# A change to a kernel

A Trainium2 kernel in raw Bass. Each change is traced through the code before it is run; then its result is given, and at the end why.

## The inputs

From the reference program:

~~~python
D_MODEL = 1024
BATCH = 1
SEQ = 512
DEPTH = 1
CHUNK = 64
BAND_CHUNKS = 9
ATTN_HEADS = 8
HEAD_DIM = 64
ATTN_WIDTH = ATTN_HEADS * HEAD_DIM
POOL_WINDOWS = (2, 4, 8, 16)
POOL_GROUPS = len(POOL_WINDOWS)
POOL_WIDTH = D_MODEL // 2
POOL_GROUP_DIM = POOL_WIDTH // POOL_GROUPS
MAX_REL_DIST = 256
N_REL = 2 * MAX_REL_DIST + 1
D_FF = 2816
CONV_WIDTH = 3
N_BRANCH = 2
IN_WIDTH = 3 * ATTN_WIDTH + POOL_WIDTH + N_BRANCH * D_MODEL
EPS = 1e-6
D_MIX = D_MODEL
D_PLE = 256
DA = D_MIX // 2
HA = 4
DA_V = DA // HA
DA_QK = DA_V // 2
DB = D_MIX - DA
HB = 16
DB_H = DB // HB
D_IN = 3 * DA + 3 * DB
GRID_W = 64
WIN_R = 8
WIN_C = 16
Q_COLS = 16
K_COLS = 32
ROPE_THETA = 10000.0
Q_BLOCK = 128
NEG = -1e30
N_GROUPS = 4
EXPERTS_PER_GROUP = 8
N_EXPERTS = N_GROUPS * EXPERTS_PER_GROUP
TOP_K = 2
D_EXPERT = 512
MOE_BLOCK = 128
_drawn_inputs = setup_inputs
def setup_inputs(seed=0):
    out = dict(first_inputs(seed))
    for name, value in second_inputs(seed + 1).items():
        if name != "x":
            out[name + "_2"] = value
    return out
def setup_inputs(seed=0):
    import zlib
    import numpy as np
    out = dict(_drawn_inputs(seed))
    spreads = {}
    factors = {'b_gate': 7.363,
     'rel_bias': 3.162,
     'conv_b': 3.314,
     'g_mix_2': 3.873,
     'g_qa_2': 4.955,
     'g_ka_2': 4.646,
     'lam_q1_2': 3.019,
     'g_sub_2': 5.012,
     'g_qb_2': 8.0,
     'g_kb_2': 8.0,
     'rpb_2': 5.716,
     'g_ffn_2': 3.219,
     'g_plg_2': 32.985,
     'g_ple_2': 35.725}
    for name, (base, spread) in spreads.items():
        noise = np.random.default_rng([zlib.crc32(name.encode()), seed]).standard_normal(out[name].shape)
        drawn = base * np.exp(spread * noise) if base else spread * noise
        out[name] = __import__('jax').numpy.asarray(drawn.astype(out[name].dtype))
    for name, factor in factors.items():
        out[name] = (out[name] * factor).astype(out[name].dtype)
    return out
~~~

## The kernel

This version passes the check below. Parts that the changes do not touch are left out, as marked.

~~~python
from collections import deque
from contextlib import ExitStack
import numpy as np
import concourse.bass as bass
from concourse import mybir
F32 = mybir.dt.float32
F32R = mybir.dt.float32r
I32 = mybir.dt.int32
ACT = mybir.ActivationFunctionType
ALU = mybir.AluOpType
AX = mybir.AxisListType.X
NTOK, D = 512, 1024
TT, KD = 4, 8
FF = 2816
UNIT = 2048
NS = 4
NSPLIT = 3
M_SZ = 42560
SPLIT0 = NS * UNIT
HT0 = SPLIT0 + NSPLIT * 2 * UNIT
R0 = HT0 + 8192
# ... lines 22 to 28 stand in the diff
EPS = 1e-6
NEG = -1e30
COLS = {}
_o = 0
for _n, _w in (("mix_pre", 8), ("ffn_pre", 8), ("mix2", 8), ("ffn2", 8), ("plg", 8), ("b_gate", 16),
               ("pool_scale", 4), ("conv_w", 132), ("conv_b", 44), ("g_sub", 1)):
    COLS[_n] = (_o, _w)
    _o += _w
NCOLS = _o
ROWS = {}
_o = 0
for _n, _w in (("qa", 64), ("ka", 64), ("qb", 32),
               ("kb", 32), ("lq1", 64), ("lk1", 64), ("lq2", 64), ("lk2", 64)):
    ROWS[_n] = (_o, _w)
    _o += _w
NROWS = _o
BIG = {"mix_post": 0, "ffn_post": 1024, "ple": 2048}
CST = {}
_o = 0
for _n, _w in (("ident", 128), ("tri", 128), ("ones", 128), ("iota", 64), ("thr", 8), ("cnt", 64),
               ("cos", 128), ("sin", 128)):
    CST[_n] = (_o, _w)
    _o += _w
NCST = _o
def ffn_order():
    steps = [([0, 1, 2], [0, 1])]
    for n in range(1, 5):
        steps.append(([2 * n + 1, 2 * n + 2], [2 * n, 2 * n + 1]))
    return steps + [([], [10])]
class Queue:
    def __init__(self, sem):
        self.sem, self.n, self.items, self.waited = sem, 0, [], {}
    def wait(self, *after):
        for t in after:
            if t is None:
                continue
            if isinstance(t, list):
                self.wait(*t)
                continue
            sem, v = t
            if self.waited.get(sem.name, 0) < v:
                self.waited[sem.name] = v
                self.items.append(lambda e, sem=sem, v=v: e.wait_ge(sem, v))
    def __call__(self, fn, *after, sig=True):
# ... lines 73 to 86 left out
class Ring:
    def __init__(self, bufs, after=None):
        self.free = deque((b, after) for b in bufs)
    def take(self):
        return self.free.popleft()
    def give(self, b, tok):
        self.free.append((b, tok))
def build(nc, x_d, wd, w1_d, w3_d, w2_d, cols_d, rows_d, cst_d, wr_d, wpg_d, pT_d, tb_d, nb_d, out_d):
    with ExitStack() as ctx:
# ... lines 96 to 99 left out
        X = sb("X", [128, TT, D])
# ... lines 101 to 107 left out
        nex_i = sb("nex_i", [1, 1], I32)
# ... lines 109 to 115 left out
        w_hi = [overlay(f"w_hi{i}", SPLIT0 + 2 * UNIT * i, UNIT) for i in range(NSPLIT)]
        w_lo = [overlay(f"w_lo{i}", SPLIT0 + 2 * UNIT * i + UNIT, UNIT) for i in range(NSPLIT)]
        AH, AL = overlay("AH", R0, NATILE, NTOK), overlay("AL", R0 + NATILE * NTOK, NATILE, NTOK)
        XSH, XSL = overlay("XSH", A0, TT, D), overlay("XSL", A0 + 4096, TT, D)
        S = overlay("S", A0 + 8192, TT, 4 * C)
        ST = [overlay(f"ST{i}", A0 + 10240 + 512 * i, NTOK) for i in range(6)]
        YH, YL = ([overlay(f"{n}{i}", A0 + 13312 + o + 2048 * i, D) for i in range(3)] for n, o in (("YH", 0), ("YL", 1024)))
        PH, PL = ([overlay(f"{n}{i}", A0 + 14336 + o + 4096 * i, UNIT) for i in range(2)]
                  for n, o in (("PH", 0), ("PL", UNIT)))
        OS = overlay("OS", A0 + 20704, TT, C)
        M = sb("M", [128, M_SZ])
# ... lines 127 to 146 left out
        def region(o, *shape):
            return mem(R0 + o, *shape)
        def area(o, *shape):
            return mem(A0 + o, *shape)
        s_pe, s_act, s_dve, s_pool, s_sp = (sem(n) for n in ("s_pe", "s_act", "s_dve", "s_pool", "s_sp"))
        pe, act, dve, pool, sp = Queue(s_pe), Queue(s_act), Queue(s_dve), Queue(s_pool), Queue(s_sp)
        engines = (pe, act, dve, pool)
# ... lines 154 to 159 left out
        banks = Ring(list(range(8)))
# ... lines 161 to 210 left out
        slots = [M[:, i * UNIT:(i + 1) * UNIT] for i in range(NS)]
        slot_sem = [sem(f"d_w{i}") for i in range(NS_MOE + NS_ONCE)]
        slot_n = [0] * (NS_MOE + NS_ONCE)
        slot_of = {}
        ready = {}
        free_slots = deque((i, None) for i in range(NS))
# ... lines 217 to 221 left out
        def issue():
            while free_slots and issued[0] < len(units):
# ... lines 224 to 226 left out
                dst = slots[i]
# ... lines 228 to 233 left out
        def W(key, k):
            n = where[key]
            return slots[slot_of[n]].rearrange("p (k n) -> p k n", k=k), ready[n]
        def Wdone(key, tok):
            if slot_of[where[key]] < NS_MOE:
# ... lines 239 to 241 left out
        def ahead():
            while split_free and to_split and split_limit[0] and where[to_split[0]] < issued[0]:
# ... lines 244 to 247 left out
                raw = slots[slot_of[n]]
                a = act(lambda e, i=i, raw=raw: e.activation(w_hi[i][:, :], raw, ACT.Copy), ready[n], tok)
                d = dve(lambda e, i=i, raw=raw: e.tensor_tensor(w_lo[i][:, :], raw, w_hi[i][:, :], ALU.subtract), a)
# ... lines 251 to 259 left out
        def allow(n, order, after=None):
# ... lines 261 to 265 left out
        for t in range(TT):
# ... lines 267 to 276 left out
        def rstd_of(ss, n, div, *after):
            ms, sq, r = stat(n), stat(n), stat(n)
            a = dve(lambda e: e.tensor_scalar(ms, ss, 1.0 / div, EPS, ALU.mult, ALU.add), *after)
            b = act(lambda e: e.activation(sq, ms, ACT.Sqrt), a)
            return r, dve(lambda e: e.reciprocal(r, sq), b)
        junk_r = Ring([junk[:, i, :] for i in range(4)])
# ... lines 283 to 298 left out
        def rstd_stages(src, div, *after):
# ... lines 300 to 302 left out
            a = dve(lambda e: e.tensor_tensor(ss, ss2[:, 0:1], ss2[:, 1:2], ALU.add), q)
            a = dve(lambda e: e.tensor_scalar(ms, ss, 1.0 / div, EPS, ALU.mult, ALU.add), a)
# ... lines 305 to 307 left out
            return r, dve(lambda e: e.reciprocal(r, sq), a)
        def norm_stages(t, gname, xt, xs, after, out, dst=None, y_r=None, keep=None, kept=None):
# ... lines 310 to 323 left out
            if keep is not None:
                c = act(lambda e: e.activation(keep[0][:, t, :], buf, ACT.Copy), a, after)
                own.append(pool(lambda e: e.tensor_tensor(keep[1][:, t, :], buf, keep[0][:, t, :], ALU.subtract), c))
# ... lines 327 to 330 left out
            for h in range(2):
                g = col(gname, 4 * h, 4).unsqueeze(2).to_broadcast([128, 4, 128])
# ... lines 333 to 347 left out
            for h, q in enumerate((pool, dve)):
                d = q(lambda e, h=h: e.tensor_tensor(HTL[places[h]], ys[h], HTH[places[h]], ALU.subtract), cs[h])
                y_r.give(ys[h].rearrange("p k n -> p (k n)"), d)
                out.append(d)
        def norm_to_T(gname, xt, xs, y_r):
            out = []
            staggered(norm_stages(t, gname, xt[t], xs, None, out, y_r=y_r) for t in range(TT))
            return out
        def gemm_T(key, nk, n0, src, after, b, bf, mcols=128):
# ... lines 357 to 379 left out
        def gemm3_tok(keys, after, t, b, bf, per_k=None, part=0):
# ... lines 381 to 391 left out
        def evac(dst, src, after, scale=None):
# ... lines 393 to 400 left out
        qT = region(0, 4, 512)
        kT = region(2048, 4, 512)
        V = region(4096, 4, 512)
        U = region(6144, 4, 528)
        attnT = region(8256, 4, 512)
        mixedT = region(10304, 4, 512)
        TB = [region(12352 + 512 * i, 512) for i in range(3)] + [mem(SPLIT0 + 512 * i, 512) for i in range(5)]
# ... lines 408 to 415 left out
        load(pool, "rows", rows[:, :], rows_d[:, 3072:3072 + NROWS].to_broadcast([128, NROWS]))
        def load_row(name, *after):
            o = BIG[name]
            load(pool, "row_" + name, rowb[:, :], rows_d[:, o:o + D].to_broadcast([128, D]), *after)
        load_row("mix_post")
        load(pool, "wr", wr[:, :, :], wr_d)
        xs_ring = Ring([region(8256 + 1024 * i, 1024) for i in range(3)])
        y_ring = Ring([region(11328 + 512 * i, 512) for i in range(2)])
        xt = [misc[f"x{t}"] for t in range(TT)]
        hT_t = norm_to_T("mix_pre", xt, xs_ring, y_ring)
# ... lines 426 to 438 left out
        for t in range(TT):
# ... lines 440 to 458 left out
        def pool_group(g):
            cur, cur_t = U[:, g, :], [u_t[g], zu]
            lo = 0
            for s in range(g + 1):
# ... lines 463 to 465 left out
                cur_t = [pool(lambda e, cur=cur, nxt=nxt, d=d, lo2=lo2: e.tensor_tensor(
                    nxt[:, lo2:528], cur[:, lo2:528], cur[:, lo2 - d:528 - d], ALU.add), cur_t, free1)]
# ... lines 468 to 473 left out
            sub = pool(lambda e: e.tensor_tensor(pl, pl, U[:, g, 16:528], ALU.subtract), fix)
# ... lines 475 to 483 left out
        sc_ring, P_ring, PT_ring = (Ring(r, free1) for r in (sc_r, P_r, PT_r))
# ... lines 485 to 488 left out
        def a0(i):
# ... lines 490 to 498 left out
            a = dve(lambda e: e.tensor_tensor_reduce(sc[:, 0:nk], bank[b][:, 0:nk], TB[h][:, 384 - 128 * qt:512], 1.0,
                                                     -3e38, ALU.add, ALU.max, mx), m, sf, misc[f"tb{h}"])
            banks.give(b, a)
            c = dve(lambda e: e.tensor_scalar(nm, mx, -1.0, None, ALU.mult), a)
            ex = act(lambda e: e.activation(P[:, 0:nk], sc[:, 0:nk], ACT.Exp, bias=nm, accum_out=rs), c, pf)
            sc_ring.give(sc, ex)
            r = dve(lambda e: e.reciprocal(rr, rs), ex)
# ... lines 506 to 546 left out
        MT = region(0, 8, 512)
        g_ring = Ring([region(4096 + 512 * i, 512) for i in range(8)], free2)
        allow(7 + 4 + 33 + 12, [0, 1], free2)
        mix_t, mt_t = [], []
        for n in range(8):
# ... lines 552 to 574 left out
            d = pool(lambda e, n=n, ga=ga, gb=gb: e.tensor_tensor(MT[:, n, :], ga, gb, ALU.add), ta, tb_, free2)
# ... lines 576 to 578 left out
        for n in range(8):
            c = act(lambda e, n=n: e.activation(HTH[:, n, :], MT[:, n, :], ACT.Copy), mix_t[n], mb)
            mt_t.append(dve(lambda e, n=n: e.tensor_tensor(HTL[:, n, :], MT[:, n, :], HTH[:, n, :], ALU.subtract), c))
        def residual_stages(halves, gname, tt, tmps, freed):
# ... lines 583 to 591 left out
            for h, q in enumerate((pool, dve)):
                hs = slice(h * 512, (h + 1) * 512)
                f.append(q(lambda e, hs=hs: e.tensor_tensor(X[:, tt, hs], X[:, tt, hs], tmp[:, hs], ALU.add), z))
# ... lines 595 to 597 left out
        tmp_ring = Ring([region(8256 + 1024 * i, 1024) for i in range(4)], mt_t)
        xs_ring = Ring([region(1024 * i, 1024) for i in range(4)], mt_t)
        y_ring = Ring([region(4096 + 512 * i, 512) for i in range(4)], mt_t)
        x_t, hT_t = [], []
        held = {}
        for h in range(2):
            for t in range(TT):
# ... lines 605 to 610 left out
        def mix_chain(t):
# ... lines 612 to 617 left out
            yield from norm_stages(t, "ffn_pre", f, xs_ring, m, hT_t, y_r=y_ring)
        staggered(mix_chain(t) for t in range(TT))
# ... lines 620 to 623 left out
        FACC = region(6144, 4, 1024)
        zv_ring = Ring([region(10240 + 512 * i, 512) for i in range(3)], free4)
        zg_ring = Ring([region(11776 + 512 * i, 512) for i in range(4)], free4)
        tile_ring = Ring(list(range(NATILE)), free4)
        facc_t = {(t, h): free4 for t in range(TT) for h in range(2)}
        def conv(b, m, z, zf, n):
            cw = [col("conv_w", i * 44 + n) for i in range(3)]
            a = act(lambda e: e.activation(z, bank[b][:, :], ACT.Identity, bias=col("conv_b", n), scale=cw[2]), m, zf)
            c = dve(lambda e: e.scalar_tensor_tensor(out=z[:, 2:512], in0=bank[b][:, 0:510], scalar=cw[0],
                                                     in1=z[:, 2:512], op0=ALU.mult, op1=ALU.add), a)
            d = dve(lambda e: e.scalar_tensor_tensor(out=z[:, 1:512], in0=bank[b][:, 0:511], scalar=cw[1],
                                                     in1=z[:, 1:512], op0=ALU.mult, op1=ALU.add), c)
# ... lines 636 to 639 left out
        def up(uu):
            for j in range(2):
# ... lines 642 to 657 left out
                lo = pool(lambda e, i=i, zg=zg: e.tensor_tensor(AL[:, i, :], zg, AH[:, i, :], ALU.subtract), hi)
# ... lines 659 to 661 left out
        def down(ds, first, last=False):
            tiles = [made.popleft() for _ in range(2 * len(ds))]
            for t in range(TT):
                for h in range(2):
# ... lines 666 to 679 left out
                    else:
                        f = dve(lambda e, dst=dst, b=b: e.tensor_tensor(dst, bank[b][:, :], dst, ALU.add), m,
# ... lines 682 to 696 left out
        tmp_ring = Ring([region(10240 + 1024 * i, 1024) for i in range(3)], last_lo[0])
        y_ring = Ring([region(4096 + 512 * i, 512) for i in range(4)], m)
        xs_ring = Ring([])
        def ffn_chain(t):
            fs = []
            for h in range(2):
                b, mt = held[t, h]
                dst = FACC[:, t, h * 512:(h + 1) * 512]
                fs.append(dve(lambda e, dst=dst, b=b: e.tensor_tensor(dst, bank[b][:, :], dst, ALU.add), mt, facc_t[t, h]))
                banks.give(b, fs[h])
            yield
            f = yield from residual_stages([(FACC[:, t, h * 512:(h + 1) * 512], fs[h]) for h in range(2)], "ffn_post", t,
                                           tmp_ring, lambda z: xs_ring.give(FACC[:, t, :], z))
            x_t.append(f)
            yield from norm_stages(t, "mix2", f, xs_ring, m, aT_t, y_r=y_ring)
        staggered(ffn_chain(t) for t in range(TT))
# ... lines 713 to 716 left out
        qaT, kaT = region(0, 4, 512), region(2048, 4, 512)
        qbT, kbT = region(4096, 4, 512), region(6144, 4, 512)
        Va = region(8192, 4, 512)
        sqr = Ring([region(10240 + 512 * i, 512) for i in range(2)], free6)
        qnr = Ring([region(11264 + 512 * i, 512) for i in range(5)], free6)
        t1r = Ring([region(6144 + 512 * i, 512) for i in range(2)], free6)
        t2r = Ring([region(7168 + 512 * i, 512) for i in range(2)], free6)
# ... lines 724 to 727 left out
        def qk_tok(unit, nh, gname, dstT, scale, rope, by_block=False):
            dh = 512 // nh
            outs = []
            def first(t):
# ... lines 732 to 736 left out
                c = dve(lambda e: e.tensor_reduce(ss, sq.rearrange("p (h d) -> p h d", h=nh), AX, ALU.add), a)
# ... lines 738 to 741 left out
                d = dve(lambda e: e.tensor_tensor(q3, bank[b][:, :].rearrange("p (h d) -> p h d", h=nh),
                                                  r.unsqueeze(2).to_broadcast([128, nh, dh]), ALU.mult), rt, qf)
                banks.give(b, d)
                g = row(gname).unsqueeze(1).to_broadcast([128, nh, dh])
                f = pool(lambda e: e.tensor_tensor(q3, q3, g, ALU.mult), d)
                if rope:
                    (t1, f1), (t2, f2) = t1r.take(), t2r.take()
                    co = con("cos")[:, t * 32:(t + 1) * 32].unsqueeze(1).to_broadcast([128, 16, 32])
                    si = con("sin")[:, t * 32:(t + 1) * 32].unsqueeze(1).to_broadcast([128, 16, 32])
# ... lines 751 to 754 left out
                    e1 = pool(lambda e: e.tensor_tensor(v4(qn, 0), v4(t1, 0), v4(t2, 1), ALU.subtract), c1, c2)
                    f = pool(lambda e: e.tensor_tensor(v4(qn, 1), v4(t1, 1), v4(t2, 0), ALU.add), e1)
# ... lines 757 to 781 left out
            for t in range(TT):
# ... lines 783 to 790 left out
        for t in range(TT):
# ... lines 792 to 799 left out
        sa, sb_ = (SPLIT0 + 2 * UNIT * split_of["in2", 10 + i][0] for i in range(2))
        sc = 3 * SPLIT0 + 6 * UNIT - sa - sb_
# ... lines 802 to 835 left out
        for i, (a_, b_) in enumerate((("lq1", "lk1"), ("lq2", "lk2"))):
            lp.append(dve(lambda e, i=i, a_=a_, b_=b_: e.tensor_tensor_reduce(
                lt[i], row(a_), row(b_), 1.0, 0.0, ALU.mult, ALU.add, lam[:, i:i + 1]), misc["rows"]))
        le = act(lambda e: e.activation(lam[:, 2:4], lam[:, 0:2], ACT.Exp), lp)
        lm0 = dve(lambda e: e.tensor_tensor(lam[:, 4:5], lam[:, 2:3], lam[:, 3:4], ALU.subtract), le)
        LAM0 = 0.8 - 0.6 * float(np.exp(0.0))
        lm = dve(lambda e: e.tensor_scalar(lam[:, 5:6], lam[:, 4:5], LAM0, None, ALU.add), lm0)
        OR = region(10240, 4, 512)
        wTr = Ring([region(12288 + 512 * i, 512) for i in range(3)], free7)
        e1r = Ring([mem(sb_ + 512 * i, 512) for i in range(4)], free7)
        e2r = Ring([mem(sb_ + 2048 + 512 * i, 512) for i in range(4)], free7)
        nb1 = mem(sc, 4, 3, 256)
        nbr = Ring([nb1], free7)
# ... lines 849 to 860 left out
        def d0(i):
# ... lines 862 to 871 left out
            E = [e1r.take(), e2r.take()]
            ex = []
            for s in range(2):
                a = dve(lambda e, s=s: e.tensor_reduce(nm[:, s:s + 1], bank[bs[s]][:, :], AX, ALU.max, negate=True), ms[s])
                x_ = act(lambda e, s=s: e.activation(E[s][0], bank[bs[s]][:, :], ACT.Exp, bias=nm[:, s:s + 1],
                                                     accum_out=rs[:, s:s + 1]), a, E[s][1])
                banks.give(bs[s], x_)
                ex.append(x_)
            r = dve(lambda e: e.reciprocal(rr[:, 0:2], rs), ex)
            l = dve(lambda e: e.tensor_tensor(rr[:, 2:3], rr[:, 1:2], lam[:, 5:6], ALU.mult), r, lm)
            t = dve(lambda e: e.tensor_scalar(E[1][0], E[1][0], rr[:, 2:3], None, ALU.mult), l)
            w = dve(lambda e: e.scalar_tensor_tensor(out=E[0][0], in0=E[0][0], scalar=rr[:, 0:1], in1=E[1][0],
                                                     op0=ALU.mult, op1=ALU.subtract), t)
            e2r.give(E[1][0], w)
            state[i] = (E[0][0], w)
        def d1(i):
# ... lines 888 to 893 left out
            wT, wf = wTr.take()
            ev = act(lambda e: e.activation(wT, bank[b][:, :], ACT.Copy), m, wf)
# ... lines 896 to 925 left out
        sqr = Ring([mem(sb_ + 512 * i, 512) for i in range(2)], free8)
        for t in range(TT):
# ... lines 928 to 931 left out
            c = dve(lambda e, ss=ss, sq=sq: e.tensor_reduce(ss, sq.rearrange("p (h d) -> p h d", h=4), AX, ALU.add), a)
            sqr.give(sq, c)
            r, rt = rstd_of(ss, 4, 128, c)
            d = dve(lambda e, o3=o3, r=r: e.tensor_tensor(o3, o3, r.unsqueeze(2).to_broadcast([128, 4, 128]), ALU.mult), rt)
# ... lines 936 to 942 left out
            f = dve(lambda e, place=place, src=src: e.scalar_tensor_tensor(
                out=HTL[place], in0=src, scalar=gs_, in1=HTH[place], op0=ALU.mult, op1=ALU.subtract), c)
# ... lines 945 to 947 left out
        allow(1, [i for i in range(NSPLIT) if SPLIT0 + 2 * UNIT * i == sb_], free8)
        nbr.give(region(0, 4, 3, 256), free8)
        nbs.append(nb_load(1))
        scr = Ring([region(8192, 4, 256), region(9216, 4, 256)], free8)
        Pr = Ring([region(3072, 4, 256), region(10240, 4, 256), region(11264, 4, 256)], free8)
        PTr = Ring([region(12288, 8, 128), mem(sc + 3072, 8, 128)], free8)
# ... lines 954 to 958 left out
        def n0(i):
# ... lines 960 to 966 left out
            for hh in range(4):
# ... lines 968 to 972 left out
                a = dve(lambda e, hh=hh, b=b: e.tensor_tensor_reduce(
                    scb[:, hh, :], bank[b][:, 0:256], nb[:, hh, jt, :], 1.0, -3e38,
                    ALU.add, ALU.max, mx[:, hh:hh + 1]), m, sf, nt)
# ... lines 976 to 978 left out
            for g in range(4):
                ex = act(lambda e, g=g: e.activation(P[:, g, :], scb[:, g, :], ACT.Exp, bias=nm[:, g:g + 1],
                                                     accum_out=rs[:, g:g + 1]), c, pf)
            scr.give(scb, ex)
            r = dve(lambda e: e.reciprocal(rr, rs), ex)
            d = dve(lambda e: e.tensor_tensor(P, P, rr.unsqueeze(2).to_broadcast([128, 4, 256]), ALU.mult), r)
# ... lines 985 to 991 left out
            PT, pf = PTr.take()
            evs = []
            for half in range(2):
                b, bf = banks.take()
                for g in range(4):
                    m = pe(lambda e, g=g, b=b, half=half: e.transpose(
                        bank[b][:, g * 128:(g + 1) * 128], P[:, g, half * 128:(half + 1) * 128], ident),
                        d, bf, sig=(g == 3))
                src = bank[b][:, :].rearrange("p (g q) -> p g q", g=4)
                ev = evac(PT[:, 4 * half:4 * half + 4, :], src, [m, pf])
                banks.give(b, ev)
                evs.append(ev)
            Pr.give(P, m)
            state[i] = (PT, evs)
        def n2(i):
            hg, j = items[i]
            PT, evs = state[i]
            if hg not in ob:
                ob[hg] = banks.take()
            b, bf = ob[hg]
            for half in range(2):
                for g in range(4):
                    m = pe(lambda e, g=g, half=half: e.matmul(
                        bank[b][32 * g:32 * g + 32, j * 128:(j + 1) * 128],
                        Vj[:, 2 * j + half, hg * 128 + 32 * g:hg * 128 + 32 * g + 32], PT[:, 4 * half + g, :],
                        start=(half == 0), stop=(half == 1), tile_position=(0, 32 * g)),
                        evs, bf, vj_t, sig=(g == 3 and half == 1))
            PTr.give(PT, m)
            if j == 3:
                for jj in range(4):
                    hi = catR[0][:, 4 + hg, :, 16 * jj:16 * jj + 16]
                    src = bank[b][:, jj * 128:(jj + 1) * 128].rearrange("p (r c) -> p r c", c=16)
                    c = act(lambda e, hi=hi, src=src: e.activation(hi, src, ACT.Copy), m)
                for jj in range(4):
                    hi, lo = (v[:, 4 + hg, :, 16 * jj:16 * jj + 16] for v in catR)
                    src = bank[b][:, jj * 128:(jj + 1) * 128].rearrange("p (r c) -> p r c", c=16)
                    o = dve(lambda e, hi=hi, lo=lo, src=src: e.tensor_tensor(lo, src, hi, ALU.subtract), c)
                banks.give(b, o)
                cat_t.append(o)
        for i in range(len(items) + 2):
            if i < len(items):
                n0(i)
            if i >= 2:
                n2(i - 2)
            if 1 <= i <= len(items):
# ... lines 1037 to 1043 stand in the diff
            banks.give(b, f)
            return f
        XNT = area(8192, 8, 512)
        xnT_t, xs_t = [], []
        bs = {}
        for h in range(2):
            bs[h] = [banks.take() for _ in range(TT)]
            ends = []
            for j in range(2):
                for t in range(TT):
                    m = gemm3_tok([("out2", 2 * h + j)], cat_t, t, *bs[h][t], part=j)
                    ends.append(m)
                split_done(("out2", 2 * h + j), m)
# ... lines 1057 to 1064 stand in the diff
            f = out2_add(1, t, bs[1][t][0], ends[4 + t])
            yield
            yield from norm_stages(t, "ffn2", [x_t[t], f], xs_ring, m, xnT_t, dst=XNT, keep=(XSH, XSL), kept=xs_t)
        staggered(out2_chain(t) for t in range(TT))
        route = area(26624, 1600)
        L = route[:, 0:144].rearrange("p (t n) -> p t n", t=4)
        RK = route[:, 144:272].rearrange("p (t e) -> p t e", t=4)
        W32 = route[:, 272:400].rearrange("p (t e) -> p t e", t=4)
        SEL = route[:, 400:528].rearrange("p (t e) -> p t e", t=4)
        ro = [528]
        def rt4(*shape):
            n = int(np.prod(shape))
            a = route[:, ro[0]:ro[0] + n]
            ro[0] += n
            if len(shape) == 2:
                a = a.rearrange("p (a b) -> p a b", a=shape[0])
            if len(shape) == 3:
                a = a.rearrange("p (a b c) -> p a b c", a=shape[0], b=shape[1])
            return a
        b, bf = banks.take()
        for k in range(KD):
            m = pe(lambda e, k=k, b=b: e.matmul(bank[b][0:36, :], wr[:, k, :], XNT[:, k, :], start=(k == 0),
                                                stop=(k == KD - 1)), xnT_t, bf, misc["wr"], sig=(k == KD - 1))
        LT = area(19456, 512)
        lt_ = act(lambda e, b=b: e.activation(LT[0:36, :], bank[b][0:36, :], ACT.Copy), m, xs_t)
        banks.give(b, lt_)
        b, bf = banks.take()
        for t in range(TT):
            m = pe(lambda e, t=t, b=b: e.transpose(bank[b][:, t * 36:(t + 1) * 36], LT[0:36, t * 128:(t + 1) * 128],
                                                   ident[0:36, 0:36]), lt_, bf, sig=(t == 3))
        lt_ = dve(lambda e, b=b: e.tensor_copy(route[:, 0:144], bank[b][:, 0:144]), m)
        banks.give(b, lt_)
        GL = L[:, :, 0:4]
        iota = con("iota")
        def first_max(src, n, after):
            mx, t, mn, oh = rt4(4), rt4(4, n), rt4(4), rt4(4, n)
            bc = lambda a: a.unsqueeze(2).to_broadcast([128, 4, n])
            a = dve(lambda e: e.tensor_reduce(mx, src, AX, ALU.max), after)
            c = dve(lambda e: e.tensor_tensor(t, src, bc(mx), ALU.is_equal), a)
            io = iota[:, 0:n].unsqueeze(1).to_broadcast([128, 4, n])
            d = dve(lambda e: e.scalar_tensor_tensor(out=t, in0=t, scalar=-100.0, in1=io, op0=ALU.mult, op1=ALU.add), c)
# ... lines 1106 to 1116 stand in the diff
                prod[:, t, :].rearrange("p (g e) -> p g e", g=4), L[:, t, 4:36].rearrange("p (g e) -> p g e", g=4),
                goh[:, t, :].unsqueeze(2).to_broadcast([128, 4, 8]), ALU.mult), gt)
        for t in range(TT):
            c = dve(lambda e, t=t: e.tensor_reduce(el[:, t, :], prod[:, t, :].rearrange("p (g e) -> p e g", g=4), AX,
                                                   ALU.add), a)
        m1, oh1, o1 = first_max(el, 8, c)
# ... lines 1123 to 1146 stand in the diff
        PRE = rt4(4, 32)
        pre_t = dve(lambda e: e.tensor_copy(PRE[:, 0, :], SEL[:, 0, :]), sel_t)
        for t in range(1, TT):
            pre_t = dve(lambda e, t=t: e.tensor_tensor(PRE[:, t, :], PRE[:, t - 1, :], SEL[:, t, :], ALU.add), pre_t)
        b, bf = banks.take()
        pe(lambda e, b=b: e.matmul(bank[b][:, 0:128], con("tri"), route[:, 400:528], start=True, stop=False), sel_t, bf,
           sig=False)
        pe(lambda e, b=b: e.matmul(bank[b][:, 32:128], con("ones"), PRE[:, 0:3, :].rearrange("p t e -> p (t e)"),
                                   start=False, stop=True), pre_t, sig=False)
        m = pe(lambda e, b=b: e.matmul(bank[b][:, 128:160], con("ones"), PRE[:, 3, :], start=True, stop=True))
        flat = lambda v: v.rearrange("p t e -> p (t e)")
        a = dve(lambda e, b=b: e.scalar_tensor_tensor(out=flat(RK), in0=bank[b][:, 0:128], scalar=1.0, in1=flat(SEL),
                                                      op0=ALU.add, op1=ALU.mult), m)
        mc, cm, nx = rt4(1), rt4(7), rt4(1)
        c = dve(lambda e, b=b: e.tensor_reduce(mc, bank[b][:, 128:160], AX, ALU.max), a)
        banks.give(b, c)
# ... lines 1163 to 1169 stand in the diff
        Sw_r = Ring([area(9216, 4, 4 * C)], free10)
        ST_r = Ring([v[:, :] for v in ST], free10)
        Y_r = Ring([(YH[i], YL[i]) for i in range(3)], free10)
        sg_r = Ring([area(19456 + 512 * i, 512) for i in range(2)], free10)
# ... lines 1174 to 1180 stand in the diff
                ib = iota.unsqueeze(1).to_broadcast([128, 4, C])
# ... lines 1182 to 1192 stand in the diff
                b, bf = banks.take()
                for kk in range(2):
                    k = 2 * kp + kk
                    for t in range(TT):
                        for i, v in enumerate((XSH, XSL)):
                            m = pe(lambda e, k=k, kk=kk, t=t, b=b, i=i, v=v: e.matmul(
                                bank[b][:, kk * 256:(kk + 1) * 256], v[:, t, k * 128:(k + 1) * 128], S[:, t, :],
                                start=(t == 0 and i == 0), stop=(t == 3 and i == 1)), a, bf, xs_t,
                                sig=(t == 3 and i == 1))
                for kk in range(2):
                    k = 2 * kp + kk
                    d = act(lambda e, k=k, kk=kk, b=b: e.activation(Xe[:, k, :], bank[b][:, kk * 256:(kk + 1) * 256],
                                                                    ACT.Copy, scale=col("ffn2", k)), m, xet_free[g % 2])
                banks.give(b, d)
                out.append(d)
            for q in range(2):
                b, bf = banks.take()
                for t in range(TT):
                    m2_ = pe(lambda e, t=t, q=q, b=b: e.transpose(bank[b][:, t * 128:(t + 1) * 128],
                                                                  Sw[:, t, q * 128:(q + 1) * 128], ident),
                             w_, bf, sig=(t == 3))
                T_, tf = ST_r.take()
                wc = stat()
                c = dve(lambda e, wc=wc, b=b: e.tensor_reduce(wc, bank[b][:, :], AX, ALU.add), m2_)
                d = dve(lambda e, T_=T_, b=b: e.tensor_scalar(T_, bank[b][:, :], 0.0, None, ALU.is_gt), m2_, tf)
                banks.give(b, d)
                swT[2 * g + q] = (T_, wc, d)
            s_free[0] = [m, w_]
            Sw_r.give(Sw, m2_)
            gath[g] = out
        hid = {}
        def hidden(p):
            Xe, xt_ = XET[(p // 2) % 2], gath[p // 2]
            o = (p % 2) * 2 * C
            ms = []
            for w in (1, 3):
                b, bf = banks.take()
                for kh in range(2):
                    us = [W(("e", w, 2 * p + s, kh), 4) for s in range(2)]
                    for k in range(4):
                        for s in range(2):
                            m = pe(lambda e, s=s, k=k, kh=kh, b=b, us=us: e.matmul(
                                bank[b][64 * s:64 * s + 64, :], Xe[:, 4 * kh + k, o + C * s:o + C * s + C],
                                us[s][0][:, k, :], start=(kh == 0 and k == 0), stop=(kh == 1 and k == 3)),
# ... lines 1237 to 1262 left out
        def second(p):
# ... lines 1264 to 1279 left out
            wc, wt_ = swT[p][1:]
            ev = []
            for h in range(2):
# ... lines 1283 to 1285 left out
                ev.append(dve(lambda e, h=h, place=place: e.scalar_tensor_tensor(
                    out=Y[1][place], in0=bank[bs[h][0]][:, :], scalar=wc, in1=Y[0][place], op0=ALU.mult,
                    op1=ALU.subtract), a))
                banks.give(bs[h][0], ev[h])
            ys[p] = (Y, ev)
        acc_t = {(t, h): [xs_t[t]] for t in range(TT) for h in range(2)}
        def scatter(ps):
            for t in range(TT):
                for h in range(2):
                    b, bf = banks.take()
                    for i, (p, q) in enumerate([(p, q) for p in ps for q in range(2)]):
                        last = i == 2 * len(ps) - 1
                        m = pe(lambda e, i=i, p=p, q=q, t=t, h=h, b=b, last=last: e.matmul(
                            bank[b][:, :], swT[p][0][:, t * 128:(t + 1) * 128], ys[p][0][q][:, h * 512:(h + 1) * 512],
                            start=(i == 0), stop=last), swT[p][2], ys[p][1], bf, sig=last)
                    dst = X[:, t, h * 512:(h + 1) * 512]
                    f = dve(lambda e, dst=dst, b=b: e.tensor_tensor(dst, bank[b][:, :], dst, ALU.add), m, acc_t[t, h])
                    banks.give(b, f)
                    acc_t[t, h] = f
            for p in ps:
                ST_r.give(swT[p][0], m)
                Y_r.give(ys[p][0], m)
        pT = area(8192, 2, 512)
        PN = area(22528, 4, 1024)
        pn_t = []
        def ple():
            w, wt = W(("ple", 0), 2)
            for t in range(TT):
                hs = []
                for h in range(2):
                    b, bf = banks.take()
                    for k in range(2):
                        m = pe(lambda e, k=k, t=t, h=h, b=b: e.matmul(
                            bank[b][:, :], pT[:, k, t * 128:(t + 1) * 128], w[:, k, h * 512:(h + 1) * 512],
                            start=(k == 0), stop=(k == 1)), wt, misc["pT"], bf, sig=(k == 1))
                    hs.append((bank[b][:, :], m, b))
                ss, s1 = stat(2), stat()
                q = sumsq(lambda i, hs=hs: hs[i][0], ss, hs[0][1], hs[1][1])
                a = dve(lambda e, s1=s1, ss=ss: e.tensor_tensor(s1, ss[:, 0:1], ss[:, 1:2], ALU.add), q)
                r, rt = rstd_of(s1, 1, D, a)
                for h in range(2):
                    z = dve(lambda e, h=h, t=t, hs=hs, r=r: e.scalar_tensor_tensor(
                        out=PN[:, t, h * 512:(h + 1) * 512], in0=hs[h][0], scalar=r,
                        in1=rowb[:, h * 512:(h + 1) * 512], op0=ALU.mult, op1=ALU.mult), rt, xet_free,
                        misc["row_ple"])
                    banks.give(hs[h][2], z)
                pn_t.append(z)
            Wdone(("ple", 0), m)
        gather(0)
        for p in range(NPAIR + 1):
            if p == NPAIR:
# ... lines 1337 to 1344 stand in the diff
                scatter([NPAIR - 2])
            if p >= 1:
                second(p - 1)
                if p % 2 and p >= 3:
                    scatter([p - 3, p - 2])
            if p < NPAIR:
                turn(p)
        scatter([NPAIR - 1])
        with nc.Block() as block:
            @block.sync
            def _(e):
                sp.run(e)
            @block.gpsimd
            def _(e):
                pool.run(e)
            @block.scalar
            def _(e):
                act.run(e)
            @block.vector
            def _(e):
                dve.run(e)
            @block.tensor
            def _(e):
                pe.run(e)
        for q in (pe, act, dve, pool, sp):
            q.items.clear()
        overflow(nc, ctx, sem, dict(nex_i=nex_i, w1=w1_d, w3=w3_d, w2=w2_d, area=area, X=X, XS=(XSH, XSL), S=OS, RK=RK,
                                    W32=W32, con=con, col=col, bank=bank, ident=ident))
        everything_done = everything()
        for q in engines:
            for s_, v_ in everything_done:
                q.waited[s_.name] = v_
        banks = Ring(list(range(8)))
        xs_ring = Ring([area(1024 * i, 1024) for i in range(3)])
        y_ring = Ring([area(4096 + 512 * i, 512) for i in range(4)])
        tmp_ring = Ring([area(26624 + 512 * i, 512) for i in range(3)])
        w_hi[:], w_lo[:] = PH, PL
        to_split.extend(("plg", i) for i in range(4))
        split_free.clear()
        split_free.extend((i, None) for i in range(2))
        split_limit[0] = 4
        hT_t = norm_to_T("plg", [None] * TT, xs_ring, y_ring)
        ahead()
        fin = []
        for n in range(4):
            wh, wl, wt = split_W(("plg", n), KD)
            cs = slice(n * 256, (n + 1) * 256)
            for t in range(TT):
# ... lines 1393 to 1399 left out
                if t == TT - 1:
# ... lines 1401 to 1406 left out
                f = dve(lambda e, cs=cs, t=t, tmp=tmp: e.tensor_tensor(
                    tmp[:, 256:512], tmp[:, 0:256], X[:, t, cs], ALU.add), z)
# ... lines 1409 to 1428 left out
def overflow(nc, ctx, sem, v):
    con, bank, ident, X, XS = v["con"], v["bank"], v["ident"], v["X"], v["XS"]
    reg = v["area"]
# ... lines 1432 to 1438 left out
    S, Sw = v["S"][:, :, :], reg(20960, 4, C)
# ... lines 1440 to 1449 left out
    n = nc.values_load(v["nex_i"][0:1, 0:1], min_val=0, max_val=NTOK // C - 1)
    with nc.If(n > 0):
        with nc.Fori(0, n):
# ... lines 1453 to 1460 left out
            with nc.Fori(0, NE) as ei:
# ... lines 1462 to 1466 left out
                a = dve(lambda e: e.tensor_scalar(cnt, cnt, 1.0, None, ALU.add), a)
                ohb = oh.unsqueeze(1).to_broadcast([128, 4, 32])
                for src, dst in ((v["RK"], rc), (v["W32"], wc)):
                    a = dve(lambda e, src=src: e.tensor_tensor(pr, src, ohb, ALU.mult), a)
                    a = dve(lambda e, dst=dst: e.tensor_reduce(dst, pr, AX, ALU.add), a)
                a = dve(lambda e: e.tensor_scalar(rc, rc, rnd, None, ALU.subtract), a)
                ib = iota.unsqueeze(1).to_broadcast([128, 4, C])
                a = dve(lambda e: e.tensor_tensor(S, ib, rc.unsqueeze(2).to_broadcast([128, 4, C]), ALU.is_equal), a)
                sw = dve(lambda e: e.tensor_tensor(Sw, S, wc.unsqueeze(2).to_broadcast([128, 4, C]), ALU.mult), a)
                for k in range(KD):
                    for i, (t, x) in enumerate([(t, x) for t in range(TT) for x in XS]):
# ... lines 1478 to 1480 left out
                for t in range(TT):
                    m2 = pe(lambda e, t=t: e.transpose(bank[1][0:C, t * 128:(t + 1) * 128], Sw[:, t, :], ident),
# ... lines 1483 to 1486 left out
                x2 = act(lambda e: e.activation(SwT[0:C, :], bank[1][0:C, :], ACT.Copy), m2)
# ... lines 1488 to 1505 left out
                for t in range(TT):
                    for hh in range(2):
# ... lines 1508 to 1511 left out
                        f = dve(lambda e, dst=dst: e.tensor_tensor(dst, bank[7][:, :], dst, ALU.add), m)
# ... lines 1513 to 1530 left out
            with nc.Block() as block:
                @block.vector
                def _(e):
                    e.tensor_scalar(rnd, rnd, float(C), None, ALU.add).then_inc(s_v, 1)
# ... lines 1535 to 1615 left out
~~~

## The check

Each version is built for the chip and then run in the instruction-level simulator with its race detector on. The run must end, and the outputs must be finite and agree with the reference within bounds. A version can fail by a data race, a semaphore race, a deadlock, NaN or inf, wrong values, a read of memory that it has not written, or a refusal by the build. The simulator fills memory that was never written with NaN and refuses most reads of bytes that still belong to an earlier tile.

## Change 1, to the kernel above

~~~diff
--- before.py
+++ after.py
@@ -22,7 +22,7 @@
 A0 = 14336
 NATILE = 6
 NS_MOE = 7
-NS_ONCE = 4
+NS_ONCE = 5
 NE = 32
 NPAIR = NE // 2
 C = 64
@@ -1037,7 +1037,7 @@
                 n1(i - 1)
         free_n = everything()
         allow(3, [i for i in range(NSPLIT) if SPLIT0 + 2 * UNIT * i != sb_], free_n)
-        xs_ring = Ring([region(5120 + 1024 * i, 1024) for i in range(4)], free_n)
+        xs_ring = Ring([region(o, 1024) for o in (5120, 8192, 9216)], free_n)
         def out2_add(h, t, b, m):
             dst = X[:, t, h * 512:(h + 1) * 512]
             f = dve(lambda e: e.tensor_tensor(dst, bank[b][:, :], dst, ALU.add), m)
@@ -1057,8 +1057,8 @@
             if h == 0:
                 x_t = [out2_add(0, t, bs[0][t][0], ends[4 + t]) for t in range(TT)]
         slots += [mem(i * UNIT, UNIT) for i in range(NS, NS_MOE)]
-        slots += [area(13312 + i * UNIT, UNIT) for i in range(3)] + [area(24576, UNIT)]
-        for i in [*range(NS_MOE, NS_MOE + NS_ONCE), *range(NS, NS_MOE)]:
+        slots += [area(o, UNIT) for o in (20480, 13312, 24576, 13312 + UNIT, 13312 + 2 * UNIT)]
+        for i in (7, 8, 9, 4, 10, 11, 5, 6):
             free_slots.append((i, m))
         issue()
         def out2_chain(t):
@@ -1106,11 +1106,6 @@
             f = dve(lambda e: e.tensor_reduce(mn, t, AX, ALU.min), d)
             return mx, oh, dve(lambda e: e.tensor_tensor(oh, t, bc(mn), ALU.is_equal), f)
         gm, goh, gt = first_max(GL, 4, lt_)
-        ge_, gs, gg = rt4(4, 4), rt4(4), rt4(4)
-        a = dve(lambda e: e.tensor_tensor(ge_, GL, gm.unsqueeze(2).to_broadcast([128, 4, 4]), ALU.subtract), gt)
-        a = act(lambda e: e.activation(ge_, ge_, ACT.Exp), a)
-        a = dve(lambda e: e.tensor_reduce(gs, ge_, AX, ALU.add), a)
-        gg_t = dve(lambda e: e.reciprocal(gg, gs), a)
         prod, el = rt4(4, 32), rt4(4, 8)
         for t in range(TT):
             a = dve(lambda e, t=t: e.tensor_tensor(
@@ -1123,24 +1118,10 @@
         el2 = rt4(4, 8)
         a = dve(lambda e: e.scalar_tensor_tensor(out=el2, in0=oh1, scalar=-3e38, in1=el, op0=ALU.mult, op1=ALU.add), o1)
         m2, oh2, o2 = first_max(el2, 8, a)
-        df, e2_, wa, wb = rt4(4), rt4(4), rt4(4), rt4(4)
-        a = dve(lambda e: e.tensor_tensor(df, m2, m1, ALU.subtract), o2)
-        x_ = act(lambda e: e.activation(e2_, df, ACT.Exp), a)
-        a = dve(lambda e: e.tensor_scalar(wa, e2_, 1.0, None, ALU.add), x_)
-        a = dve(lambda e: e.reciprocal(wa, wa), a)
-        a = dve(lambda e: e.tensor_tensor(wa, wa, gg, ALU.mult), a, gg_t)
-        a = dve(lambda e: e.tensor_tensor(wb, wa, e2_, ALU.mult), a)
-        w8, s8, w8b = rt4(4, 8), rt4(4, 8), rt4(4, 8)
-        bc8 = lambda v: v.unsqueeze(2).to_broadcast([128, 4, 8])
-        a = dve(lambda e: e.tensor_tensor(w8, oh1, bc8(wa), ALU.mult), a)
-        c = dve(lambda e: e.tensor_tensor(w8b, oh2, bc8(wb), ALU.mult), a)
-        a = dve(lambda e: e.tensor_tensor(w8, w8, w8b, ALU.add), c)
-        c = dve(lambda e: e.tensor_tensor(s8, oh1, oh2, ALU.add), a)
+        s8 = rt4(4, 8)
+        c = dve(lambda e: e.tensor_tensor(s8, oh1, oh2, ALU.add), o2)
         for t in range(TT):
             gb_ = goh[:, t, :].unsqueeze(2).to_broadcast([128, 4, 8])
-            dve(lambda e, t=t, gb_=gb_: e.tensor_tensor(
-                W32[:, t, :].rearrange("p (g e) -> p g e", g=4), w8[:, t, :].unsqueeze(1).to_broadcast([128, 4, 8]),
-                gb_, ALU.mult), c)
             sel_t = dve(lambda e, t=t, gb_=gb_: e.tensor_tensor(
                 SEL[:, t, :].rearrange("p (g e) -> p g e", g=4), s8[:, t, :].unsqueeze(1).to_broadcast([128, 4, 8]),
                 gb_, ALU.mult), c)
@@ -1163,7 +1144,31 @@
         rk_t = dve(lambda e: e.tensor_scalar(flat(RK), flat(RK), -1.0, None, ALU.add), c)
         c = dve(lambda e: e.tensor_scalar(cm, con("thr")[:, 0:7], mc, None, ALU.is_lt), c)
         c = dve(lambda e: e.tensor_reduce(nx, cm, AX, ALU.add), c)
-        nx_t = dve(lambda e: e.tensor_copy(nex_i[:, :], nx[0:1, :]), c)
+        dve(lambda e: e.tensor_copy(nex_i[:, :], nx[0:1, :]), c)
+        def weights():
+            ge_, gs, gg = rt4(4, 4), rt4(4), rt4(4)
+            a = dve(lambda e: e.tensor_tensor(ge_, GL, gm.unsqueeze(2).to_broadcast([128, 4, 4]), ALU.subtract), gt)
+            a = act(lambda e: e.activation(ge_, ge_, ACT.Exp), a)
+            a = dve(lambda e: e.tensor_reduce(gs, ge_, AX, ALU.add), a)
+            gg_t = dve(lambda e: e.reciprocal(gg, gs), a)
+            df, e2_, wa, wb = rt4(4), rt4(4), rt4(4), rt4(4)
+            a = dve(lambda e: e.tensor_tensor(df, m2, m1, ALU.subtract), o2)
+            x_ = act(lambda e: e.activation(e2_, df, ACT.Exp), a)
+            a = dve(lambda e: e.tensor_scalar(wa, e2_, 1.0, None, ALU.add), x_)
+            a = dve(lambda e: e.reciprocal(wa, wa), a)
+            a = dve(lambda e: e.tensor_tensor(wa, wa, gg, ALU.mult), a, gg_t)
+            a = dve(lambda e: e.tensor_tensor(wb, wa, e2_, ALU.mult), a)
+            w8, w8b = rt4(4, 8), rt4(4, 8)
+            bc8 = lambda v: v.unsqueeze(2).to_broadcast([128, 4, 8])
+            a = dve(lambda e: e.tensor_tensor(w8, oh1, bc8(wa), ALU.mult), a)
+            c = dve(lambda e: e.tensor_tensor(w8b, oh2, bc8(wb), ALU.mult), a)
+            a = dve(lambda e: e.tensor_tensor(w8, w8, w8b, ALU.add), c)
+            for t in range(TT):
+                gb_ = goh[:, t, :].unsqueeze(2).to_broadcast([128, 4, 8])
+                w = dve(lambda e, t=t, gb_=gb_: e.tensor_tensor(
+                    W32[:, t, :].rearrange("p (g e) -> p g e", g=4), w8[:, t, :].unsqueeze(1).to_broadcast([128, 4, 8]),
+                    gb_, ALU.mult), a)
+            return w
         XET = [area(22528 + 2048 * i, 8, 256) for i in range(2)]
         free10 = everything()
         s_free = [free10]
@@ -1174,7 +1179,7 @@
         hd_r = Ring([area(20480 + 512 * i, 512) for i in range(2)], free10)
         hT_r = Ring([area(21504 + 512 * i, 512) for i in range(2)], free10)
         xet_free = [free10, free10]
-        gath, swT = {}, {}
+        gath, swT, w32_t = {}, {}, []
         def gather(g):
             Sw, wf = Sw_r.take()
             for t in range(TT):
@@ -1182,11 +1187,13 @@
                 rb = RK[:, t, 4 * g:4 * g + 4].unsqueeze(2).to_broadcast([128, 4, C])
                 a = dve(lambda e, t=t, ib=ib, rb=rb: e.tensor_tensor(
                     S[:, t, :].rearrange("p (e s) -> p e s", e=4), ib, rb, ALU.is_equal), rk_t, s_free[0])
+            if g == 0:
+                w32_t.append(weights())
             for t in range(TT):
                 wb_ = W32[:, t, 4 * g:4 * g + 4].unsqueeze(2).to_broadcast([128, 4, C])
                 w_ = pool(lambda e, t=t, wb_=wb_: e.tensor_tensor(
                     Sw[:, t, :].rearrange("p (e s) -> p e s", e=4), S[:, t, :].rearrange("p (e s) -> p e s", e=4),
-                    wb_, ALU.mult), a, wf)
+                    wb_, ALU.mult), a, wf, w32_t)
             Xe = XET[g % 2]
             out = []
             for kp in range(4):
@@ -1337,8 +1344,8 @@
                 ple()
             if p < NPAIR:
                 hidden(p)
-                if p % 2 == 0 and p // 2 + 1 < NE // 4:
-                    gather(p // 2 + 1)
+                if p == 1 or p >= 2 and p % 2 == 0 and p // 2 + 1 < NE // 4:
+                    gather((p + 1) // 2 if p == 1 else p // 2 + 1)
                 if p == NPAIR - 2:
                     load(pool, "pT", pT, pT_d, s_free[0])
             if p == NPAIR:
~~~

### Trace

1. The diff in order.
- `NS_ONCE` goes from 4 to 5: `slot_sem` and `slot_n` get 12 entries.
- `xs_ring` goes from four buffers to three, at regions 5120, 8192 and 9216.
- Slots 7 to 11 are areas 20480, 13312, 24576, 15360 and 17408, freed in the order 7, 8, 9, 4, 10, 11, 5, 6, all with token `m`.
- The softmax weights leave the router and become `weights()`, called inside `gather(0)`.
- `SEL` now depends on `o2` through `s8`; `nx_t` is dropped.
- The Pool product `Sw` also waits `w32_t`.
- `gather(1)` moves from p = 0 to p = 1.

2. Addresses. `SPLIT0` = 8192, `HT0` = 8192 + 3·4096 = 20480, `R0` = 28672 and `A0` = 14336, so region(o) is area(o + 14336). `slots` holds 4 + 3 + 5 = 12 entries, matching `NS_MOE + NS_ONCE`. The xs buffers are areas 19456–20480, 22528–23552 and 23552–24576. Slots: 7 at 20480–22528, 8 at 13312–15360, 10 at 15360–17408, 11 at 17408–19456, 9 at 24576–26624. `route` starts at 26624 and XNT is 8192–12288. Slots, xs buffers, XNT and `route` are all disjoint. The xs buffers carry `free_n`, taken after the neighbourhood loop, so earlier tenants of region 8192–10240 (`scr`) are finished.

3. Does token `m` suffice for the DMA into slot 7, which is region 6144–8192? The tenant last printed there is `kbT` (region 6144, 2048 wide). Its attention reads feed scores, then P, then the `n2` matmuls, then `cat_t`, which the out2 `gemm3_tok` matmuls receive. The skill's TensorE page says matmuls start and complete in program order, and `m` is the last out2 matmul. Slot 9 covers the P buffers at region 10240 and 11264: these are read by PE transposes earlier in the same queue. Slot 8 overlaps the tail of the HT area, whose reader is out2 up to `m`.

4. Can three xs buffers run dry at build time? `take` is a bare `popleft`. `out2_chain` staggers four generators through `norm_stages`. The first `norm_to_T("mix_pre", ...)` also staggers four through a ring of three. The `keep` branch as printed adds one Activation and one Pool op and no yield, so the distance from take to give does not grow there. The give itself is in a left-out line. If the ring has an entry, its token orders the fourth write behind the first buffer's readers.

5. Which unit lands where? The `out2` units vacate slots 0–3 as they are split; then the list is consumed. With units in the order `hidden` uses them, pair 0's eight w1/w3 units get 2, 3, 0, 1, 7, 8, 9, 4. The next four, pair 1's w1, get 10, 11, 5, 6. The unit list is left out; this order is inferred from the reads in `hidden` and `second`.

6. Slot 7 sits under `hd_r` (20480–21504) and `hT_r` (21504–22528), whose `free10` does not cover the reads of that slot. It would hold the first w3 unit, so the question is whether `hd` is written before w3 has been multiplied. The gate has its own buffers, `sg_r` at 19456–20480. A product that takes the w3 bank must wait for `stop=(kh == 1 and k == 3)`, after the last read of slot 7. The writing lines are left out; nothing printed writes `hd` earlier. `hT` is filled by `turn(0)`, after `hidden(0)`.

7. Slots 8, 10 and 11 lie under Y0, Y1 and Y2. `second(0)` runs at p = 1 and writes Y0 from its own PSUM results, after `hidden(0)` on PE: slot 8 is finished. Y1 is written by `second(1)`, after `hidden(1)` has read slots 10 and 11; Y2 by `second(2)`. None of these five slots is refilled: `Wdone` tests `slot_of[where[key]] < NS_MOE`.

8. Slot 9 is exactly XET[1], 24576–26624. `gather(1)` now follows `hidden(1)`. Its evacuations wait on `m` from gather matmuls queued after `hidden(0)`, the reader of slot 9. XET[0] (22528–24576) overlaps two xs buffers, but its first writes wait `xet_free[0]` = `free10`.

9. Gather schedule by hand. g = 0 comes before the loop. p = 1 gives (1+1)//2 = 1; p = 2 gives 2; p = 4 gives 3; p = 12 gives 7; p = 14 gives 8, rejected by `< NE // 4`. Precedence reads as `p == 1 or (p >= 2 and ...)`. `hidden(2)` is the first reader of `gath[1]` and comes after p = 1. `second(2)` at p = 3 is the first user of `swT[2]`. ST_r has 6 entries: 6, 4 after g0, 2 after g1, 0 after g2 at p = 2. `scatter([0, 1])` at p = 3 returns 2 before p = 4 takes 2, so no empty pop. Y_r is touched by the same `second`/`scatter` sequence.
   `gather(2)` overwrites XET[0] after `hidden(1)` on PE, and its matmuls precede the evacuation.

10. `weights()`: names and tokens. `GL`, `gm`, `goh`, `gt`, `m1`, `m2`, `oh1`, `oh2`, `o2` exist before the call, and no printed line rebinds them afterwards, which matters because the lambdas run later. The inner `a` is local to `weights`, so `gather`'s `a` remains the last `S` token. The `wa` chain waits `a` and `gg_t`; `w8b` waits the `w8` write; the sum waits `c`; the four `W32` writes wait `a`. The returned token is the last of four writes on DVE, a strict FIFO queue, and counts the earlier ones.

11. Readers of the moved values. `W32` is read by Pool in every gather, and `w32_t` holds the token before the first use because the append precedes the loop. `overflow` reads it after the main Block. `SEL` needs only `oh1`, `oh2` and `goh`; its `c` waits `o2`. `PRE` still follows `sel_t`. No printed line uses `nx_t`; the `nex_i` write precedes `everything()`.

12. Can the new work inside `gather(0)` lock? DVE runs S, then weights; Activation runs two Exp ops fed by DVE; Pool waits DVE; PE waits the S token, and its transposes wait Pool. Every wait points to work issued earlier, and Activation's evacuations of Xe come after the Exps, which need nothing from PE's gather. Operands are all SBUF, so Pool's products are legal.

13. Space in `route`. From 528: first_max 40, prod and el 160, first_max 72, el2 32, first_max 72, s8 32 give 936; PRE 128 and 9 more give 1073; weights takes 24 + 16 + 64, giving 1177 of 1600.

14. Weighing. No printed line yields a fault. The riskiest new access is the load into slot 7 under `hd_r`, closed by `hd` following the w3 matmuls, which rests partly on left-out lines; next is the three-deep `xs_ring`, supported by the same depth in `norm_to_T`. For the Y buffers, PE order together with the unit order closes the overlap. Arithmetic is only moved, not altered, so values should hold. The forecast is a pass.

Verdict before the run: it passes the check (chance of passing: 83 in 100).

### Result

The version passed the check.

## Why change 1 passed

A near version failed with a data race:

~~~text
RaceCondition: Single-core race (core 0)
WRITE(M) without proper synchronization with prior op WRITE(M) that updates d_w7 to 16, but this WRITE only waited on d_w7 >= 0. The prior op is SDMA packets on HWDGE queue of SP (qSPDynamicHW) engines 0,1,2,3,4,5,6,7,8,9,10,11,12,13,14,15 (#85 on engine 0).
Prior Instruction I-219 :  SP DMACopy wait:S[s_pe]>=548 out=[dt.float32@M_set+34816:[[42560, 128], [512, 4], [1, 512]]] in=[dt.float32@in_w3_set:[[512, 128], [65536, 4], [1, 512]]] queue=qSPDynamicHW mode=Copy oob_is_err=True cce_op=AluOpType.bypass single_packet=False ant_dge_precooked=True  update:S[d_w7]+=16
[cut]
~~~

From that version to this one:

~~~diff
--- before.py
+++ after.py
@@ -1038,5 +1038,5 @@
         free_n = everything()
         allow(3, [i for i in range(NSPLIT) if SPLIT0 + 2 * UNIT * i != sb_], free_n)
-        xs_ring = Ring([region(5120 + 1024 * i, 1024) for i in range(4)], free_n)
+        xs_ring = Ring([region(o, 1024) for o in (5120, 8192, 9216)], free_n)
         def out2_add(h, t, b, m):
             dst = X[:, t, h * 512:(h + 1) * 512]
~~~

The easiest place to break was the scratch memory of the normalisation in `out2_chain`. The change puts slot 7 at `area(20480)`, which is M offset 14336 + 20480 = 34816, up to 36864, and loads it as soon as `m` is reached. The `xs_ring` buffers are written in the same stretch of the program, by `out2_chain`, and are first taken with the token `free_n`, which was collected before that load was issued and so does not cover it.

The line that keeps this right is `xs_ring = Ring([region(o, 1024) for o in (5120, 8192, 9216)], free_n)`. Its buffers are areas 19456–20480, 22528–23552 and 23552–24576, on either side of slot 7.

The near version kept `region(5120 + 1024 * i, 1024)` for four buffers, areas 19456–23552. Buffers 1 and 2 (20480–22528) are exactly slot 7. Its message names I-219, a load of `in_w3_set` to `M_set+34816` that waits `S[s_pe]>=548` and updates `d_w7`, and a later WRITE(M) that waits `d_w7 >= 0`. The second instruction is cut; it is likely a normalisation write into one of those two buffers. The rule comes from the message: a write of bytes that an earlier DMA on SP's queue writes needs a wait that covers that DMA. In the kernel before the change, no slot lay in 19456–23552.

The trace in hindsight. The forecast was right. Step 2 decided it: it set out the three xs buffers and the five new slots, and the recounted ranges are disjoint. Step 14 ranked slot 7 under `hd_r` and the ring depth higher than this overlap, though the near version's race is in the overlap. 

Steps 4, 5 and 6 rested in part on left-out lines: the give inside `norm_stages`, the unit list and the write of `hd`. The passing build settles that three buffers do not run dry. The near message puts a w3 unit in slot 7, which agrees with step 5's inferred order there. The clean run leaves no reported race on `hd_r` in the simulator; the chip was not run.

To carry over. When a change lets weight loads start early into a new address range, convert every scratch ring still written after that point to the same base and check that the ranges do not meet, or that the ring's writes wait for the last reader of the loaded weights.
